# A change to a kernel

A Trainium2 kernel in raw Bass. Each change is traced through the code before it is run; then its result is given, and at the end why.

## The inputs

From the reference program:

~~~python
D_MODEL = 1024
BATCH = 1
SEQ = 2048
DEPTH = 1
CHUNK = 64
D_MIX = D_MODEL
ATTN_WIDTH = D_MIX // 2
HEAD_DIM = 64
N_HEADS = ATTN_WIDTH // HEAD_DIM
N_KV_HEADS = 2
GQA_GROUP = N_HEADS // N_KV_HEADS
WINDOW = 128
WINDOW_CHUNKS = WINDOW // CHUNK
ROPE_THETA = 500000.0
ROPE_DIM = HEAD_DIM // 4
POOL_WIDTH = D_MIX - ATTN_WIDTH
POOL_WINDOWS = (2, 4, 8, 16)
POOL_GROUP = POOL_WIDTH // len(POOL_WINDOWS)
KV_WIDTH = N_KV_HEADS * HEAD_DIM
IN_COLS = ATTN_WIDTH + 2 * KV_WIDTH + POOL_WIDTH
N_EXPERTS = 128
EXPERT_DIM = 256
TOP_K = 8
N_EXPERT_GROUPS = 8
TOPK_GROUPS = 4
ROUTED_SCALE = 2.5
SHARED_DIM = EXPERT_DIM
EXPERT_BLOCK = 128
EPS = 1e-6
N_MOD = 6
kernel_name = "hybrid_swa_sink_pool_moe_adaln_block"
_drawn_inputs = setup_inputs
def setup_inputs(seed: int = 0) -> dict:
    key = jax.random.key(seed)
    ks = jax.random.split(key, 24)
    nrm = lambda k, shape, s: jax.random.normal(k, shape, jnp.float32) * s
    L, D, E, F = DEPTH, D_MODEL, N_EXPERTS, EXPERT_DIM
    x = nrm(ks[0], (BATCH, SEQ, D), 1.0)
    c = nrm(ks[1], (BATCH, D), 1.0)
    offs = jax.random.randint(ks[2], (BATCH, 1), 0, 4096, dtype=jnp.int32)
    positions = (offs + jnp.arange(SEQ, dtype=jnp.int32)[None, :]).astype(jnp.int32)
    return {
        "x": x,
        "c": c,
        "positions": positions,
        "ada_w": nrm(ks[3], (L, D, N_MOD * D), 0.5 * D ** -0.5),
        "ada_b": nrm(ks[4], (L, N_MOD * D), 0.02),
        "norm1_g": 1.0 + nrm(ks[5], (L, D), 0.02),
        "w_in": nrm(ks[6], (L, D, IN_COLS), D ** -0.5),
        "attn_sinks": nrm(ks[7], (L, N_HEADS), 0.5),
        "pool_w": nrm(ks[8], (L, len(POOL_WINDOWS), POOL_GROUP, POOL_GROUP), POOL_GROUP ** -0.5),
        "pool_scale": 1.0 + nrm(ks[9], (L, POOL_WIDTH), 0.1),
        "w_out": nrm(ks[10], (L, D_MIX, D), D_MIX ** -0.5),
        "norm2_g": 1.0 + nrm(ks[11], (L, D), 0.02),
        "w_router": nrm(ks[12], (L, D, E), D ** -0.5),
        "router_bias": nrm(ks[13], (L, E), 0.01),
        "w_gate_e": nrm(ks[14], (L, E, D, F), D ** -0.5),
        "w_up_e": nrm(ks[15], (L, E, D, F), D ** -0.5),
        "w_down_e": nrm(ks[16], (L, E, F, D), F ** -0.5),
        "w_sh_gate": nrm(ks[17], (L, D, SHARED_DIM), D ** -0.5),
        "w_sh_up": nrm(ks[18], (L, D, SHARED_DIM), D ** -0.5),
        "w_sh_down": nrm(ks[19], (L, SHARED_DIM, D), SHARED_DIM ** -0.5),
        "final_g": 1.0 + nrm(ks[20], (D,), 0.02),
    }
def setup_inputs(seed=0):
    import zlib
    import numpy as np
    out = dict(_drawn_inputs(seed))
    spreads = {}
    factors = {'norm1_g': 3.485, 'attn_sinks': 200.0, 'final_g': 26.835}
    for name, (base, spread) in spreads.items():
        noise = np.random.default_rng([zlib.crc32(name.encode()), seed]).standard_normal(out[name].shape)
        drawn = base * np.exp(spread * noise) if base else spread * noise
        out[name] = __import__('jax').numpy.asarray(drawn.astype(out[name].dtype))
    for name, factor in factors.items():
        out[name] = (out[name] * factor).astype(out[name].dtype)
    return out
~~~

## The kernel

This version passes the check below. Parts that the changes do not touch are left out, as marked.

~~~python
import concourse.bass as bass
from concourse import mybir
from contextlib import ExitStack
import numpy as np
P = 128
T = 2048
D = 1024
KD = D // P
NT = T // P
HD = 64
NH = 8
QW = NH * HD
# ... lines 13 to 32 left out
DVE_PER_TILE = 40
# ... lines 34 to 44 left out
EDGE = 16
# ... lines 46 to 83 left out
    def link(self, ins):
        ins.then_inc(self.sem, 1)
        self.n += 1
        self.wait()
# ... lines 88 to 92 left out
def build(nc, A, out):
# ... lines 94 to 97 left out
    with ctx:
# ... lines 99 to 111 left out
        ident = C("ident")
# ... lines 113 to 118 left out
        A1, B1, A2, B2 = (arena[:, 20480 + n * D:20480 + (n + 1) * D] for n in range(4))
# ... lines 120 to 129 left out
        S = arena[:, 33792:44672]
# ... lines 131 to 138 left out
        xin = take(D)
        xn = xin
# ... lines 141 to 169 left out
        NPC = 5
# ... lines 171 to 174 left out
        cb = arena[:, 32768:33792].rearrange("p (k n) -> p k n", k=KD)
        mod_b = arena[:, 38912:40448].rearrange("p (q n) -> p q n", q=3)
# ... lines 177 to 179 left out
        gain = arena[:, 41472:41984]
        smallc = sb("smallc", [P, 256])
        col = lambda n, w=1: smallc[:, n:n + w]
        ssq1, v1, l1, y1, t1, r1 = (col(n) for n in range(6))
# ... lines 184 to 197 left out
        recb = sb("recb", [P, 4], i32)
        tab = arena[0:1, 46208:46208 + NTABS * P].bitcast(i32)
        nu_i = sb("nu_i", [1, 1], i32)
        rec = sb("rec", [P, UNROLL, 2], i32)
# ... lines 202 to 217 stand in the diff
            w_g w_u w_d v_cg a_cd xg_r0 xg_r1 xg_r2 xg_r3 xg_used gu_done eg_done h_ready hT_p hT_a xgT_a xgT_v y_done y_v added
            f_add f_in0 f_in1 f_in2 f_in3 f_in4 f_sq f_v f_ln f_y f_out f_st f_g f_go f_ch""".split()
        s = {n: sem(n) for n in names}
        def W8(eng, name, val):
# ... lines 222 to 224 left out
        def settle(eng):
            eng.sem_inc(s["settled"], 1)
        def ok(j):
            return not isinstance(j, int) or 0 <= j < NT
        def tiles(eng, step, chain=None, per_tile=0, between={}):
            for i in range(-2, 2):
                step(i)
                if i in between:
                    between[i]()
            if chain:
                n0 = chain.n
            with eng.Fori(2, 14) as i:
                if chain:
                    chain.base, chain.n = eng.snap(i * per_tile + (n0 - 2 * per_tile)), 0
                step(i)
                if chain:
                    assert chain.n == per_tile, ("per tile", chain.n)
            if chain:
                chain.base, chain.n = 0, n0 + 12 * per_tile
            for i in range(14, 18):
                step(i)
                if i in between:
                    between[i]()
# ... lines 248 to 294 left out
        def _(sp):
            sp.dma_start(smallc[:, 0:KD], A["c"][0, :].rearrange("(k p) -> p k", p=P)).then_inc(s["c_vec"], 16)
            sp.dma_start(sinkb[:, :], A["attn_sinks"][0:1, :].to_broadcast([P, NH])).then_inc(s["c_pos"], 16)
            sp.dma_start(pos_i[:, :], A["positions"][0, :].rearrange("(t p) -> p t", p=P)).then_inc(s["c_pos"], 16)
            sp.dma_start(xin, A["x"][0][0:P, :]).then_inc(s["s_xin"], 16)
            ada_w = A["ada_w"][0].rearrange("(k p) n -> k p n", p=P)
            ada_b = A["ada_b"][0:1, :].rearrange("a (q j n) -> a q j n", q=3, j=4)
            def piece(m):
                q, k = m // KD, m % KD
                W8(sp, "p_pc", m - NPC + 1)
                sp.dma_start(pieces[m % NPC], ada_w[k][:, PCW * q:PCW * (q + 1)]).then_inc(s[f"c_pc{m % NPC}"], 16)
            b0, b1 = AT["band0"][0], AT["bandp"][0] + AT["bandp"][1]
            sp.dma_start(cst[:, b1:NCONST], A["consts"][:, b1:NCONST]).then_inc(s["c_cst"], 16)
            for m in range(NPC):
                piece(m)
            sp.dma_start(cst[:, 0:b0], A["consts"][:, 0:b0]).then_inc(s["c_cst"], 16)
            w_in = A["w_in"][0].rearrange("(c k p) n -> c p k n", p=P, k=2)
            for c in range(4):
                sp.dma_start(WRAW[:, 2 * c * IN:2 * (c + 1) * IN].rearrange("p (k n) -> p k n", k=2), w_in[c]).then_inc(s[f"c_win{c}"], 16)
            sp.wait_ge(s["v_fill"], 1)
# ... lines 315 to 321 stand in the diff
            sp.dma_start(pscale[:, :], A["pool_scale"][0, :].rearrange("(g d) -> d g", d=P)).then_inc(s["c_wt"], 16)
            sp.dma_start(rbias[:, :], A["router_bias"][0:1, :].to_broadcast([P, E])).then_inc(s["c_rest"], 16)
            sp.dma_start(cst[:, b0:b1], A["consts"][:, b0:b1]).then_inc(s["c_band"], 16)
            sp.wait_ge(s["c_win2"], 16)
            for m in range(KD, KD + NPC):
                piece(m)
            sp.wait_ge(s["z_rec"], 2)
            quarters = rec_tab[0:E * T, :].rearrange("(e h t) a -> h e (t a)", e=E, h=4)
            for n in range(4):
                sp.dma_start(quarters[n], pad_rec).then_inc(s["z_fill"], 16)
            sp.dma_start(rec_tab[E * T:E * T + P, :].rearrange("(p t) a -> p (t a)", p=1), pad_rec[0:1, 0:2 * P]).then_inc(s["z_fill"], 16)
            sp.wait_ge(s["p_xT"], 1)
            sp.dma_start(xin, A["x"][0][P:2 * P, :]).then_inc(s["s_xin"], 16)
            for m in range(KD + NPC, 2 * KD + NPC):
                piece(m)
            wo = A["w_out"][0]
            sp.dma_start(wpf, wo[512:1024, :].rearrange("(j p) n -> p j n", p=P)).then_inc(s["c_wp"], 16)
            sp.wait_ge(s["p_xT"], 2)
            sp.dma_start(xin, A["x"][0][2 * P:3 * P, :]).then_inc(s["s_xin"], 16)
            for m in range(2 * KD + NPC, NPIECE):
                piece(m)
            sp.wait_ge(s["p_pc"], NPIECE - 2)
            sp.dma_start(w_out[0:HD, 0:4, :], wo[0:256, :].rearrange("(j d) n -> d j n", d=HD)).then_inc(s["c_wo0"], 16)
            sp.dma_start(w_out[HD:P, 0:4, :], wo[256:512, :].rearrange("(j d) n -> d j n", d=HD)).then_inc(s["c_wo0"], 16)
            sp.wait_ge(s["p_pc"], NPIECE)
            sp.dma_start(w_rt, A["w_router"][0].rearrange("(p k) n -> p k n", p=P)).then_inc(s["c_rest"], 16)
            def step(i):
                if ok(i + 2) and not (isinstance(i, int) and i <= 0):
                    W8(sp, "p_xT", i + 2)
                    sp.dma_start(xin, rows(A["x"][0], i + 2)).then_inc(s["s_xin"], 16)
                if ok(i - 1):
                    W8(sp, "v_x1", i)
# ... lines 354 to 356 left out
                if ok(i - 1):
                    W8(sp, "v_h2", i)
# ... lines 359 to 361 left out
                if ok(i):
                    W8(sp, "st_h2", 16 * i)
                    W8(sp, "p_h2T", i)
                    if isinstance(i, int) and i == 0:
                        sp.wait_ge(s["v_fold"], 4)
# ... lines 367 to 394 left out
            def first_rows():
                sp.wait_ge(s["v_xn"], NT)
# ... lines 397 to 403 left out
            def modulation_row():
                sp.wait_ge(s["v_sum"], 3)
                for j in range(2):
                    sp.dma_start(g2_tab[:, 512 * j:512 * (j + 1)], mod_b[64 + 32 * j:65 + 32 * j, 2, :]).then_inc(s["g2_st"], 16)
            def gate2():
# ... lines 409 to 411 left out
                sp.wait_ge(s["g2_st"], 32)
                sp.wait_ge(s["p_wo"], NT)
                sp.dma_start(G2, g2_tab[0:1, :].to_broadcast([P, D])).then_inc(s["g2_ld"], 16)
# ... lines 415 to 472 left out
            sp.dma_start(FG, A["final_g"].rearrange("(a n) -> a n", a=1).to_broadcast([P, D])).then_inc(s["f_g"], 16)
# ... lines 474 to 487 left out
        def _(g):
            v = pad_rec.rearrange("p (a b c) -> p a b c", b=P, c=2)
            g.iota(v[:, :, :, 0], pattern=[[0, T // P // 4], [1, P]], base=PAD, channel_multiplier=0).then_inc(s["z_rec"], 1)
            g.memset(v[:, :, :, 1], 0).then_inc(s["z_rec"], 1)
            g.wait_ge(s["z_dve"], 1)
            for n in range(2):
                g.dma_start(acc_tab[2 * T + n:2 * T + n + 1, 0:512], zeros).then_inc(s["added"], 16)
            def step(i):
                if ok(i - 2):
                    W8(g, "v_recs", i - 1)
# ... lines 498 to 501 left out
            g.wait_ge(s["z_fill"], 80)
            tiles(g, step)
# ... lines 504 to 509 left out
            g.memset(arena[:, 34816:34816 + AHEAD * D], 0.0).then_inc(s["z_pool"], 1)
# ... lines 511 to 516 left out
            g.wait_ge(s["z_pool"], 1)
# ... lines 518 to 546 left out
            g.sem_inc(s["f_go"], 1)
        @block.scalar
        def _(act):
            ch = Chain(act, s["a_ch"])
            A_ = nc.scalar.activation
            act.wait_ge(s["c_vec"], 16)
            A_(smallc[:, 8:16], smallc[:, 0:8], ACT.Exp, scale=-1.0).then_inc(s["a_c"], 1)
            act.wait_ge(s["v_trig"], 2)
            A_(trig[:, 0], trig[:, 0], ACT.Sin)
            A_(trig[:, 1], trig[:, 1], ACT.Sin).then_inc(s["a_trig"], 1)
            def w_in_high():
                for k in range(KD):
                    act.wait_ge(s[f"c_win{k // 2}"], 16)
                    nc.scalar.copy(WI[:, k * IN:(k + 1) * IN], WRAW[:, k * IN:(k + 1) * IN]).then_inc(s["a_wi"], 1)
            def step(i):
                if ok(i + 1):
                    W8(act, "p_xT", i + 2)
                    A_(xh[:, 0:4, :], B[2].rearrange("p (a b) -> p a b", a=4), ACT.Copy)
                    A_(xh[:, 4:8, :], B[3].rearrange("p (a b) -> p a b", a=4), ACT.Copy).then_inc(s["a_xT"], 1)
                if ok(i - 1):
                    W8(act, "v_x1", i)
                    ch.link(A_(sq, x1, ACT.Square, accum_out=ssq2))
                    act.sem_inc(s["a_sq2"], 1)
                    W8(act, "v_v2", i)
                    ch.link(A_(l2, v2, ACT.Ln))
                    A_(y2, l2, ACT.Exp, scale=-0.5).then_inc(s["a_y2"], 1)
                if ok(i):
                    W8(act, "v_sub", i + 1)
# ... lines 575 to 577 left out
                    last.then_inc(s["a_exp"], 1)
                if ok(i + 2):
                    W8(act, "s_xin", 16 * i + 48)
                    ch.link(A_(sq, xin, ACT.Square, accum_out=ssq1))
                    act.sem_inc(s["a_sq1"], 1)
# ... lines 583 to 588 stand in the diff
                    A_(qk[:, 8:10, :], B[5][:, 0:P].rearrange("p (a b) -> p a b", a=2), ACT.Copy).then_inc(s["a_qk"], 1)
                if ok(i):
                    W8(act, "p_bd", i + 1)
                    A_(xh[:, 4:8, :], B[7].rearrange("p (a b) -> p a b", a=4), ACT.Copy).then_inc(s["a_mh"], 1)
                if ok(i + 1):
                    if ok(i):
                        ch.link(A_(uP, uC, ACT.Copy))
                    A_(uC[:, 0:256], B[5][:, 256:512], ACT.Copy)
                    A_(uC[:, 256:512], B[6][:, 0:256], ACT.Copy).then_inc(s["a_u"], 1)
                    if isinstance(i, int) and i == -1:
                        act.wait_ge(s["p_pw"], 1)
                        A_(poolwT, B[7].rearrange("p (a b) -> p a b", a=4), ACT.Copy).then_inc(s["a_pw"], 1)
                    if isinstance(i, int) and i == 0:
                        for j in range(8):
                            act.wait_ge(s["p_po"], j + 1)
                            A_(WHP[:, j // 2, (j % 2) * 512:(j % 2 + 1) * 512], pool_bank(j), ACT.Copy).then_inc(s["a_po"], 1)
                if ok(i - 1):
# ... lines 606 to 615 left out
                    A_(h2T[:, 0:4, :], B[2].rearrange("p (a b) -> p a b", a=4), ACT.Copy)
                    A_(h2T[:, 4:8, :], B[3].rearrange("p (a b) -> p a b", a=4), ACT.Copy).then_inc(s["a_h2T"], 1)
                if ok(i):
                    W8(act, "p_PT", i + 1)
                    A_(PT[:, 0:4, :], B[0].rearrange("p (a b) -> p a b", a=4), ACT.Copy).then_inc(s["a_PT"], 1)
                    if isinstance(i, int) and i == 0:
                        for k in range(2):
                            act.wait_ge(s["v_fold"], k + 1)
                            A_(WHA[:, k, :], waf[:, k, :], ACT.Copy).then_inc(s["a_wh"], 1)
                if ok(i - 1):
# ... lines 626 to 629 left out
                    W8(act, "v_mask", i - 1)
                    A_(scores, B[6][:, 0:E], ACT.Exp, scale=-1.0).then_inc(s["a_rt"], 1)
                if ok(i):
                    W8(act, "p_pv", i + 1)
                    A_(xh[:, 0:2, :], B[0][:, 0:256].rearrange("p (a b) -> p a b", a=2), ACT.Copy)
                    A_(mixf[:, 2:4, :], B[0][:, 256:512].rearrange("p (a b) -> p a b", a=2), ACT.Copy).then_inc(s["a_aT"], 1)
                if ok(i + 1):
                    if ok(i):
                        ch.link(A_(vE[HD:P, :], vC[HD:P, :], ACT.Copy))
                    A_(vE[0:HD, :], B[5][0:HD, P:2 * P], ACT.Copy)
                    A_(vC, B[5][:, P:2 * P], ACT.Copy).then_inc(s["a_v"], 1)
                if ok(i + 1):
                    W8(act, "p_qkT", i + 2)
                    A_(qT, B[6].rearrange("p (a b) -> p a b", a=4), ACT.Copy)
                    if ok(i):
                        ch.link(A_(kb[:, HD:P], kb[:, 3 * HD:4 * HD], ACT.Copy))
                    A_(kb[:, P:2 * P], B[7][:, 0:P], ACT.Copy)
                    A_(kb[:, 0:HD], B[7][:, 0:HD], ACT.Copy).then_inc(s["a_qkT"], 1)
# ... lines 648 to 651 left out
            def shared_hidden(j):
                act.wait_ge(s["sh_hp"], j + 1)
                W8(act, "sh_y", j - 1)
                A_(hTs[j % 2], hidden_bank(j).rearrange("p (a b) -> p a b", a=2), ACT.Copy).then_inc(s["sh_hT"], 1)
            w_in_high()
            act.wait_ge(s["v_wo"], 1)
            tiles(act, step, ch, ACT_PER_TILE)
# ... lines 659 to 666 left out
            def rows_upper():
                A_(xTm[:, 0:4, :], B[2].rearrange("p (a b) -> p a b", a=4), ACT.Copy).then_inc(s["xgT_a"], 1)
            def hidden_T():
                A_(hT, B[6][:, 0:F].rearrange("p (a b) -> p a b", a=2), ACT.Copy).then_inc(s["hT_a"], 1)
# ... lines 671 to 702 left out
            for n, (lo, hi) in enumerate(groups):
# ... lines 704 to 713 left out
        def _(v):
            ch = Chain(v, s["v_ch"])
            V = nc.vector
            link = ch.link
            V.memset(zeros, 0.0).then_inc(s["z_dve"], 1)
            V.memset(gain, 1.0)
            V.memset(mod_b, 0.0).then_inc(s["v_fill"], 1)
            v.wait_ge(s["c_vec"], 16)
# ... lines 722 to 725 left out
            V.tensor_copy(cb, smallc[:, 8:16].unsqueeze(2).to_broadcast([P, KD, P])).then_inc(s["v_cb"], 1)
            v.wait_ge(s["c_pos"], 32)
            v.wait_ge(s["c_cst"], 32)
            link(V.tensor_copy(col(192, NT), pos_i[:, :]))
            ang = trig[:, 1]
            link(V.tensor_tensor(trig[:, 1], col(192, NT).unsqueeze(2).to_broadcast([P, NT, ROT]),
                                 C("inv").unsqueeze(1).to_broadcast([P, NT, ROT]), ALU.mult))
# ... lines 733 to 743 left out
            V.tensor_scalar(turns, turns, LIM, -LIM, ALU.min, ALU.max).then_inc(s["v_trig"], 1)
            V.tensor_scalar(ang, ang, LIM, -LIM, ALU.min, ALU.max).then_inc(s["v_trig"], 1)
            V.tensor_scalar(tri16, C("iota"), C("tok")[:, 0:1], None, ALU.is_gt).then_inc(s["v_c16"], 1)
            V.memset(ones16, 1.0).then_inc(s["v_c16"], 1)
            V.tensor_copy(toki[:, :], C("tok"))
            v.wait_ge(s["a_trig"], 1)
            link(V.tensor_scalar(trig[:, 1, :, 0:8], trig[:, 1, :, 0:8], -1.0, None, ALU.mult))
            V.memset(vE, 0.0)
            V.memset(kb, 0.0)
            link(V.tensor_scalar(base, C("iota"), float(T), None, ALU.mult))
# ... lines 754 to 761 stand in the diff
                    add = V.scalar_tensor_tensor(out=mod_b[gained, q], in0=mod_b[gained, q], scalar=1.0, in1=gain[gained, :], op0=ALU.add, op1=ALU.mult)
                add.then_inc(s["v_sum"], 1)
# ... lines 764 to 780 stand in the diff
                v.wait_ge(s["z_fill"], 80)
                v.wait_ge(s["added"], 32)
            def rstd_begin(ssq, vv, ready, n):
                W8(v, ready[0], n)
                V.tensor_scalar(vv, ssq, 1.0 / D, EPS, ALU.mult, ALU.add).then_inc(s[ready[1]], 1)
            def rstd_end(vv, y, t, r, ready, got, n):
                W8(v, got, n)
                W8(v, ready, n)
                link(V.tensor_tensor(t, y, y, ALU.mult))
# ... lines 790 to 795 stand in the diff
                V.tensor_tensor(hbs.rearrange("t (k p) -> t p k", k=2), egs.rearrange("t (p k) -> t p k", k=2),
                                shared_bank(j)[:, F:2 * F].rearrange("t (p k) -> t p k", k=2), ALU.mult).then_inc(s["sh_h"], 1)
            def shared_out(j):
                v.wait_ge(s["sh_y"], j + 1)
                W8(v, "sh_st", 16 * (j - 1))
                if j == 0:
                    v.wait_ge(s["g2_ld"], 16)
                V.tensor_tensor(yss[j % 2][:, 0:512], B[4], G2[:, 0:512], ALU.mult)
                V.tensor_tensor(yss[j % 2][:, 512:1024], B[5], G2[:, 512:1024], ALU.mult).then_inc(s["sh_ys"], 1)
            def shared(j):
                shared_gated(j)
                shared_out(j - 1)
            def next_rows(i):
                if ok(i + 2):
                    rstd_end(v1, y1, t1, r1, "v_v1", "a_y1", i + 3)
                    W8(v, "p_xT", i + 2)
                    link(V.scalar_tensor_tensor(out=xn, in0=xin, scalar=r1, in1=A1, op0=ALU.mult, op1=ALU.mult))
                    V.tensor_tensor(xn, xn, B1, ALU.add).then_inc(s["v_xn"], 1)
            def attention_low(i):
                W8(v, "a_aT", i + 1)
                V.tensor_tensor(xl[:, 0:2, :], B[0][:, 0:256].rearrange("p (a b) -> p a b", a=2), xhf[:, 0:2, :], ALU.subtract).then_inc(s["v_al"], 1)
            def step(i):
                last_tile = isinstance(i, int) and i == NT
                if ok(i - 1):
# ... lines 820 to 822 left out
                    V.tensor_tensor(x1[:, 512:1024], B[5], xres[:, 512:1024], ALU.add).then_inc(s["v_x1"], 1)
                if ok(i + 1):
                    W8(v, "a_xT", i + 2)
                    V.tensor_tensor(xl[:, 0:4, :], B[2].rearrange("p (a b) -> p a b", a=4), xhf[:, 0:4, :], ALU.subtract)
                    V.tensor_tensor(xl[:, 4:8, :], B[3].rearrange("p (a b) -> p a b", a=4), xhf[:, 4:8, :], ALU.subtract).then_inc(s["v_xl"], 1)
                if ok(i):
# ... lines 829 to 836 left out
                    V.tensor_scalar(sneg, smax, -1.0, None, ALU.mult).then_inc(s["v_sub"], 1)
                    if isinstance(i, int) and i == 0:
                        v.wait_ge(s["c_wt"], 16)
                        v.wait_ge(s["c_wp"], 16)
                        for g_ in range(NPG):
                            V.scalar_tensor_tensor(out=wpf[:, g_, :], in0=wpf[:, g_, :], scalar=pscale[:, g_:g_ + 1], in1=G1, op0=ALU.mult, op1=ALU.mult).then_inc(s["v_sc"], 1)
                if ok(i - 1):
                    rstd_begin(ssq2, v2, ("a_sq2", "v_v2"), i)
# ... lines 845 to 847 left out
                if ok(i - 2):
                    W8(v, "p_rk", i - 1)
                    link(V.tensor_tensor(rk, B[6][:, 0:E], base, ALU.add))
                    V.tensor_tensor(base, base, B[6][:, E:2 * E], ALU.add).then_inc(s["v_rank"], 1)
                if ok(i - 2):
                    W8(v, "st_rec", 128 * (i - 2))
                    link(V.tensor_tensor(tmp, oh, rk.unsqueeze(1).to_broadcast([P, TOPK, E]), ALU.mult))
# ... lines 855 to 858 left out
                    V.tensor_copy(recs[:, :, 0].bitcast(i32), tk.to_broadcast([P, TOPK])).then_inc(s["v_recs"], 1)
                if ok(i - 1):
                    rstd_end(v2, y2, t2, r2, "v_v2", "a_y2", i)
                    W8(v, "v_x1", i)
                    W8(v, "st_x1", 16 * i)
                    W8(v, "st_hT", 16 * (i - 1))
                    link(V.scalar_tensor_tensor(out=tmpf, in0=x1, scalar=r2, in1=A2, op0=ALU.mult, op1=ALU.mult))
                    V.tensor_tensor(h2.rearrange("t (k p) -> t p k", k=KD), tmpf.rearrange("t (p k) -> t p k", k=KD),
# ... lines 867 to 873 stand in the diff
                    link(V.tensor_tensor(sden, sden, sexp, ALU.add))
                    link(V.reciprocal(sinv, sden))
                    V.tensor_tensor(sc, sc, sinv.unsqueeze(2).to_broadcast([P, NH, P]), ALU.mult).then_inc(s["v_P"], 1)
                if isinstance(i, int) and i == -1:
                    next_rows(i)
                if ok(i + 1):
# ... lines 880 to 883 left out
                    V.tensor_tensor(ropeA, qk[:, :, 0:ROT], cosv.to_broadcast([P, NH + 2, ROT]), ALU.mult)
                    V.tensor_tensor(ropeB[:, :, 0:8], qk[:, :, 8:16], sinv_[:, :, 0:8].to_broadcast([P, NH + 2, 8]), ALU.mult)
                    link(V.tensor_tensor(ropeB[:, :, 8:16], qk[:, :, 0:8], sinv_[:, :, 8:16].to_broadcast([P, NH + 2, 8]), ALU.mult))
                    V.tensor_tensor(qk[:, :, 0:ROT], ropeA, ropeB, ALU.add).then_inc(s["v_rope"], 1)
                if ok(i):
                    W8(v, "a_mh", i + 1)
                    V.tensor_tensor(xl[:, 4:8, :], B[7].rearrange("p (a b) -> p a b", a=4), xhf[:, 4:8, :], ALU.subtract).then_inc(s["v_ml"], 1)
                if isinstance(i, int) and i == 0:
                    for j in range(8):
                        v.wait_ge(s["a_po"], j + 1)
                        ns = slice((j % 2) * 512, (j % 2 + 1) * 512)
                        V.tensor_tensor(WLP[:, j // 2, ns], pool_bank(j), WHP[:, j // 2, ns].bitcast(f32), ALU.subtract).then_inc(s["v_po"], 1)
                    v.wait_ge(s["c_wo0"], 32)
                    for k in range(2):
                        V.tensor_tensor(waf[:, k, :], w_out[:, k, :], G1, ALU.mult).then_inc(s["v_fold"], 1)
                if isinstance(i, int) and i == NT - 1:
                    shared_gated(1)
                if ok(i):
                    W8(v, "p_PT", i + 1)
                    V.tensor_copy(PT[:, 4:8, :], B[1].rearrange("p (a b) -> p a b", a=4)).then_inc(s["v_PT"], 1)
                if isinstance(i, int) and i == 0:
                    for k in range(2, 4):
                        V.tensor_tensor(w_out[:, k, :], w_out[:, k, :], G1, ALU.mult).then_inc(s["v_fold"], 1)
                    for k in range(2):
                        v.wait_ge(s["a_wh"], k + 1)
# ... lines 909 to 915 stand in the diff
                if last_tile:
                    shared_out(1)
                    shared_gated(3)
                    shared_out(2)
                    shared(4)
                if ok(i - 1):
                    W8(v, "a_rt", i)
                    W8(v, "c_rest", 32)
# ... lines 924 to 937 left out
                    link(V.tensor_tensor(gsel, C("iotag").unsqueeze(2).to_broadcast([P, NG, TOPG]),
                                         gif[:, 0:TOPG].unsqueeze(1).to_broadcast([P, NG, TOPG]), ALU.is_equal))
# ... lines 940 to 942 left out
                    link(V.tensor_tensor(cv, cv, gm.unsqueeze(2).to_broadcast([P, NG, GE]), ALU.mult))
                    link(V.tensor_tensor(cv, cv, gneg.unsqueeze(2).to_broadcast([P, NG, GE]), ALU.add))
                    settle(v)
                    if last_tile:
                        shared(5)
# ... lines 948 to 953 left out
                    V.tensor_tensor(mask16, choice, repl, ALU.not_equal).then_inc(s["v_c16"], 1)
                    link(V.tensor_copy(eif, ei[:, :]))
                    if isinstance(i, int) and i == 1:
                        v.wait_ge(s["g2_st"], 32)
                    W8(v, "st_hT", 16 * i)
                    link(V.tensor_tensor(oh, C("iota").unsqueeze(1).to_broadcast([P, TOPK, E]),
                                         eif.unsqueeze(2).to_broadcast([P, TOPK, E]), ALU.is_equal))
                    link(V.tensor_tensor(tmp, oh, scores.unsqueeze(1).to_broadcast([P, TOPK, E]), ALU.mult))
                    link(V.tensor_reduce(s8, tmp, AX.X, ALU.add))
                    link(V.tensor_reduce(wsum, s8, AX.X, ALU.add))
                    link(V.reciprocal(winv, wsum))
                    link(V.tensor_scalar(s8, s8, winv, ROUTED_SCALE, ALU.mult, ALU.mult))
                    v.sem_inc(s["v_mask"], 1)
# ... lines 967 to 973 stand in the diff
            link(V.tensor_scalar(nsub, cnt, 1.0 / SUB, 63.0 / 128, ALU.mult, ALU.add))
            link(V.tensor_scalar(nsub, nsub, MAGIC, None, ALU.add))
            link(V.tensor_scalar(nsub, nsub, -MAGIC, 1.0, ALU.add, ALU.max))
            link(V.memset(sg[:, 0:E], 1.0))
            link(V.tensor_tensor_scan(cum, sg[:, 0:E], nsub, 0.0, ALU.mult, ALU.add))
            total, units, first, slot, lc, lq, last, diag = gs[:, 0:1], gs[:, 1:2], gm8[:, 0:4], gm[:, 0:4], gneg[:, 0:4], m8[:, 0:4], eif[:, 0:1], s8[:, 0:1]
            for n in range(4):
                link(V.tensor_tensor(le, cum, C("sub")[:, n:n + 1].to_broadcast([P, E]), ALU.is_le))
# ... lines 982 to 987 left out
            shared(8)
# ... lines 989 to 995 left out
            link(V.tensor_tensor(sg[:, 0:E], cum, ident, ALU.mult))
# ... lines 997 to 1004 left out
            shared(9)
# ... lines 1006 to 1008 left out
            shared(10)
            v.wait_ge(s["e_rec"], 64)
            for h in range(2):
                hs = slice(h * SUB, (h + 1) * SUB)
# ... lines 1013 to 1015 left out
            shared(11)
# ... lines 1017 to 1022 left out
            v.sem_inc(s["y_v"], 1)
# ... lines 1024 to 1038 left out
            shared(12)
            gu_copy(0, 0)
            for j in range(13, NT):
                shared(j)
# ... lines 1043 to 1104 left out
        def _(pe):
            mm, tr = nc.tensor.matmul, nc.tensor.transpose
            pe.wait_ge(s["v_cb"], 1)
            def piece(m, bank):
                k = m % KD
                pe.wait_ge(s[f"c_pc{m % NPC}"], 16 * (m // NPC + 1))
                for j in range(4):
                    last = mm(bank[32 * j:32 * j + 32, :], cb[:, k, 32 * j:32 * j + 32], pieces[m % NPC][:, 512 * j:512 * (j + 1)],
                              start=(k == 0), stop=(k == KD - 1))
                last.then_inc(s["p_pc"], 1)
            def spread(q, banks, rows=4):
# ... lines 1116 to 1128 stand in the diff
                        piece(m, B[0])
                if i == 0:
                    for m in ((16, 17, 18, 19, 20), (21, 22), (23,))[n]:
                        piece(m, B[2])
            gu_view = lambda w: w.rearrange("p (a n) -> p a n", a=2)[:, :, 0:F]
            def shared_gate_up(j, ks):
                bank = shared_bank(j)
                for k in ks:
                    last = mm(bank, xTs[j % 4][:, k, :], gu_view(arena[:, SHS * EW + k * F:SHS * EW + k * F + GUW]), start=(k == 0), stop=(k == KD - 1))
# ... lines 1138 to 1142 left out
            def shared_hidden(j):
                pe.wait_ge(s["sh_h"], j + 1)
                for k in range(2):
                    last = tr(hidden_bank(j)[:, k * P:(k + 1) * P], hbs[:, k * P:(k + 1) * P], ident)
# ... lines 1147 to 1149 left out
            def shared_down(j):
                pe.wait_ge(s["sh_hT"], j + 1)
                W8(pe, "sh_ys", j)
                W8(pe, "v_x1", NT)
                for c in range(2):
                    for k in range(2):
                        at = SHS * EW + GUW + k * D + c * 512
                        last = mm(B[4 + c], hTs[j % 2][:, k, :], arena[:, at:at + 512], start=(k == 0), stop=(k == 1))
                last.then_inc(s["sh_y"], 1)
            def shared(j):
                shared_begin(j)
                if j:
                    shared_hidden(j - 1)
                shared_end(j)
                if j:
                    shared_down(j - 1)
            def shared_first():
                pe.wait_ge(s["w_g"], 16)
                pe.wait_ge(s["w_u"], 16)
                pe.wait_ge(s["v_x1"], NT - 1)
                shared_begin(0)
                shared_end(0)
                pe.wait_ge(s["v_rank"], NT - 2)
# ... lines 1173 to 1187 left out
            def shared_next():
                shared(5)
                shared(6)
            def pool_weights():
                pe.wait_ge(s["a_pw"], 1)
                pe.wait_ge(s["a_exp"], 1)
                for j in range(8):
                    if j == 3:
                        pe.wait_ge(s["v_ml"], 1)
                    pe.wait_ge(s["v_sc"], j // 2 + 1)
                    W8(pe, "v_po", j - 3)
                    mm(pool_bank(j), poolwT[:, j // 2, :], wpf[:, j // 2, (j % 2) * 512:(j % 2 + 1) * 512],
                       start=True, stop=True).then_inc(s["p_po"], 1)
                pe.wait_ge(s["v_po"], 6)
            def out_pool(i, n):
                cs = slice(n * 512, (n + 1) * 512)
                W8(pe, "a_mh", i + 1)
                if isinstance(i, int) and i == 0:
                    pe.wait_ge(s["v_po"], 8)
                for k in range(4, KD):
                    mm(B[4 + n], xh[:, k, :], WHP[:, k - 4, cs], start=(k == 4), stop=False)
                    mm(B[4 + n], xh[:, k, :], WLP[:, k - 4, cs], start=False, stop=False)
                W8(pe, "v_ml", i + 1)
                for k in range(4, KD):
                    mm(B[4 + n], xl[:, k, :], WHP[:, k - 4, cs], start=False, stop=False)
            def out_attention(i, n):
                cs = slice(n * 512, (n + 1) * 512)
                W8(pe, "a_aT", i + 1)
                if isinstance(i, int) and i == 0:
                    pe.wait_ge(s["v_fold"], 4)
                for k in range(2, 4):
                    mm(B[4 + n], mixf[:, k, :], w_out[:, k, cs], start=False, stop=False)
                if isinstance(i, int) and i == 0:
                    pe.wait_ge(s["a_wh"], 2)
                    pe.wait_ge(s["v_wl"], 2)
                for k in range(2):
                    mm(B[4 + n], xh[:, k, :], WHA[:, k, cs], start=False, stop=False)
                    mm(B[4 + n], xh[:, k, :], WLA[:, k, cs], start=False, stop=False)
                W8(pe, "v_al", i + 1)
                for k in range(2):
                    last = mm(B[4 + n], xl[:, k, :], WHA[:, k, cs], start=False, stop=(k == 1))
                return last
            def transposes(banks, src, name):
                for k in range(KD):
                    last = tr(B[banks[k // 4]][:, (k % 4) * P:(k % 4 + 1) * P], src[:, k * P:(k + 1) * P], ident)
# ... lines 1233 to 1240 stand in the diff
                        pe.wait_ge(s["c_pw"], 16)
                        for g_ in range(NPG):
                            last = tr(B[7][:, g_ * P:(g_ + 1) * P], poolw[:, g_, :], ident)
                        last.then_inc(s["p_pw"], 1)
                    if isinstance(i, int) and i == 0:
                        spread(1, (B[1], B[0]))
# ... lines 1247 to 1253 stand in the diff
                        rs = slice(HD * g_, HD * g_ + HD)
                        for c in range(2):
                            last = mm(B[g_][c * HD:(c + 1) * HD, j * P:(j + 1) * P], qT[rs, j, c * HD:(c + 1) * HD],
                                      kb[rs, c * P:(c + 1) * P], start=True, stop=True)
                    last.then_inc(s["p_sc"], 1)
                if ok(i):
                    W8(pe, "a_u", i + 1)
                    W8(pe, "c_band", 16)
                    for g_ in range(NPG):
                        cs, es = slice(g_ * P, (g_ + 1) * P), slice(g_ * EDGE, (g_ + 1) * EDGE)
                        edge, rest = slice(g_ * P, g_ * P + EDGE), slice(g_ * P + EDGE, (g_ + 1) * P)
                        if isinstance(i, int) and i == 0:
                            mm(B[7][:, rest], uC[:, cs], C("band")[:, rest], start=True, stop=True)
                            last = mm(B[7][:, edge], uC[:, cs], C("band0")[:, es], start=True, stop=True)
                        else:
                            mm(B[7][:, cs], uC[:, cs], C("band")[:, cs], start=True, stop=False)
                            last = mm(B[7][:, g_ * P:g_ * P + NEAR], uP[:, cs], C("bandp")[:, g_ * NEAR:(g_ + 1) * NEAR], start=False, stop=True)
                    last.then_inc(s["p_bd"], 1)
                if ok(i - 2):
                    W8(pe, "v_mask", i - 1)
                    W8(pe, "v_c16", i + 1)
                    W8(pe, "v_rank", i - 2)
                    mm(B[6][:, 0:E], tri16, mask16, start=True, stop=True)
                    mm(B[6][:, E:2 * E], ones16, mask16, start=True, stop=True).then_inc(s["p_rk"], 1)
                if ok(i + 1):
                    W8(pe, "a_xT", i + 2)
# ... lines 1280 to 1285 stand in the diff
                        cs = slice(n * 512, n * 512 + w)
                        for k in range(KD):
                            mm(B[4 + n][:, 0:w], xh[:, k, :], w_hi[:, k, cs], start=(k == 0), stop=False)
                            mm(B[4 + n][:, 0:w], xh[:, k, :], w_lo[:, k, cs], start=False, stop=False)
                        if n == 0:
                            W8(pe, "v_xl", i + 2)
                        for k in range(KD):
                            last = mm(B[4 + n][:, 0:w], xl[:, k, :], w_hi[:, k, cs], start=False, stop=(k == KD - 1))
# ... lines 1294 to 1303 left out
                if ok(i - 1):
                    W8(pe, "v_h2", i)
                    transposes((2, 3), h2, "p_h2T")
                if ok(i):
                    W8(pe, "v_P", i + 1)
                    for h in range(NH):
                        last = tr(B[h // 4][:, (h % 4) * P:(h % 4 + 1) * P], sc[:, h, :], ident)
# ... lines 1311 to 1316 left out
                if ok(i - 1):
                    if isinstance(i, int) and i == NT:
                        shared(4)
                    W8(pe, "a_h2T", i)
                    W8(pe, "c_rest", 32)
                    if ok(i + 1):
                        W8(pe, "a_u", i + 2)
                    W8(pe, "v_rank", i - 1)
                    if isinstance(i, int) and i == NT - 1:
                        pe.wait_ge(s["sh_h"], 2)
                    for k in range(KD):
                        last = mm(B[6][:, 0:E], h2T[:, k, :], w_rt[:, k, :], start=(k == 0), stop=(k == KD - 1))
                    last.then_inc(s["p_rt"], 1)
                if ok(i):
                    W8(pe, "a_PT", i + 1)
                    W8(pe, "v_PT", i + 1)
                    W8(pe, "a_v", i + 1)
                    O = B[0].rearrange("p (a b) -> p a b", a=4)
                    for g_ in range(2):
                        for c, vv in ((0, vE), (1, vC)):
                            last = mm(O[g_ * HD:(g_ + 1) * HD, :, c * HD:(c + 1) * HD], vv[:, g_ * HD:(g_ + 1) * HD],
                                      PT[:, 4 * g_:4 * g_ + 4, c * HD:(c + 1) * HD], start=True, stop=True)
                    last.then_inc(s["p_pv"], 1)
                if ok(i + 1):
                    W8(pe, "v_rope", i + 2)
                    if ok(i):
                        W8(pe, "v_ml", i + 1)
                    else:
                        pe.wait_ge(s["a_pw"], 1)
                    W8(pe, "a_rt", i)
                    W8(pe, "a_u", i + 2)
                    for k in range(4):
                        tr(B[6][:, k * P:(k + 1) * P], qkf[:, k * P:(k + 1) * P], ident)
                    last = tr(B[7][:, 0:P], qkf[:, 4 * P:5 * P], ident)
# ... lines 1351 to 1360 left out
            pe.wait_ge(s["v_wo"], 1)
            tiles(pe, step, between={0: lambda: spread(2, (B[3], B[2]), 2), NT - 1: shared_second, NT: shared_next})
            for j in range(7, 10):
                shared(j)
            pe.wait_ge(s["e_off"], 2)
            for c in range(NTABS):
                row = mm(B[6 if c < 4 else 3][0:1, (c % 4) * P:(c % 4 + 1) * P], offf[:, c:c + 1], ident, start=True, stop=True)
            row.then_inc(s["e_row"], 1)
            for j in range(10, 12):
                shared(j)
            pe.wait_ge(s["e_rf"], 1)
            for k in range(2):
                for n in range(2):
                    last = tr(B[2][:, (2 * k + n) * P:(2 * k + n + 1) * P], RK[:, k, n, :], ident)
# ... lines 1375 to 1458 left out
~~~

## The check

Each version is built for the chip and then run in the instruction-level simulator with its race detector on. The run must end, and the outputs must be finite and agree with the reference within bounds. A version can fail by a data race, a semaphore race, a deadlock, NaN or inf, wrong values, a read of memory that it has not written, or a refusal by the build. The simulator fills memory that was never written with NaN and refuses most reads of bytes that still belong to an earlier tile.

## Change 1, to the kernel above

~~~diff
--- before.py
+++ after.py
@@ -202,16 +202,18 @@
         rec_last = sb("rec_last", [P, 2], i32)
         PB = ctx.enter_context(nc.psum_tensor("PB", [P, 8, 512], f32))
         B = [PB[:, n, :] for n in range(8)]
+        def first_bank(n):
+            return B[(1, 6, 5, 4)[n]]
         def pool_bank(j):
             return B[(1, 0, 3, 7)[j % 4]]
         def shared_bank(j):
             return B[5 + j] if j < 2 else B[0 if j % 2 else 7]
         def hidden_bank(j):
             return B[4][:, 0:F] if j == 0 else B[1][:, (j % 2) * F:(j % 2 + 1) * F]
-        names = """c_wt c_cst c_pos c_pc0 c_pc1 c_pc2 c_pc3 c_pc4 c_win0 c_win1 c_win2 c_win3 c_small c_vec c_rest c_bias c_wo0 c_wp c_pw c_band v_fill settled a_wi v_wi v_fold v_xl z_pool z_fill z_rec z_dve
+        names = """c_wt c_cst c_pos c_pc0 c_pc1 c_pc2 c_pc3 c_pc4 c_win0 c_win1 c_win2 c_win3 c_vec c_rest c_bias c_wo0 c_wp c_pw c_band v_fill settled a_wi v_wi v_fold v_xl z_pool z_fill z_rec z_dve
             p_pc p_bc p_xT p_sc p_rk p_proj p_bd p_h2T p_PT p_rt p_pv p_pw p_po p_qkT p_wo
             a_c a_trig a_xT a_exp a_qk a_u a_h2T a_PT a_rt a_v a_aT a_qkT a_sq1 a_y1 a_sq2 a_y2 a_ch
-            v_cb v_sum v_bc v_trig v_wo v_x1 v_sub v_v1 v_v2 v_h2 v_P v_rank v_recs v_rope v_ml v_al v_sc v_po v_wl a_mh a_pw a_po a_wh g2_st g2_ld v_PT v_mask v_xn v_ch v_c16
+            v_cb v_sum bc_out v_trig v_wo v_x1 v_sub v_v1 v_v2 v_h2 v_P v_rank v_recs v_rope v_ml v_al v_sc v_po v_wl a_mh a_pw a_po a_wh g2_st g2_ld v_PT v_mask v_xn v_row0 v_ch v_c16
             s_xin s_xres st_x1 st_h2 st_hT st_rec
             sh_x0 sh_x1 sh_x2 sh_x3 sh_gu sh_eg sh_h sh_hp sh_hT sh_y sh_ys sh_st
             e_off e_row e_tab e_rec e_rf e_rT v_rec v_rec_last
@@ -315,7 +317,7 @@
             for j in range(4):
                 sp.dma_start(mod_b[32 * j:32 * j + 1], ada_b[:, :, j, :]).then_inc(s["c_bias"], 16)
                 src = A["norm2_g"] if j < 2 else A["norm1_g"]
-                sp.dma_start(gain[32 * j:32 * j + 1, :], src[0:1, 512 * (j % 2):512 * (j % 2 + 1)]).then_inc(s["c_small"], 16)
+                sp.dma_start(gain[32 * j:32 * j + 1, :], src[0:1, 512 * (j % 2):512 * (j % 2 + 1)]).then_inc(s["c_bias"], 16)
             for m in range(NPC, KD):
                 piece(m)
             sp.dma_start(poolw, A["pool_w"][0].rearrange("g c d -> c g d")).then_inc(s["c_pw"], 16)
@@ -583,6 +585,12 @@
                     W8(act, "v_v1", i + 3)
                     ch.link(A_(l1, v1, ACT.Ln))
                     A_(y1, l1, ACT.Exp, scale=-0.5).then_inc(s["a_y1"], 1)
+                    if isinstance(i, int) and i == -2:
+                        for n in range(4):
+                            dst = A1 if n < 2 else B1
+                            act.wait_ge(s["p_bc"], n + 1)
+                            act.wait_ge(s["v_row0"], n + 1)
+                            A_(dst[:, (n % 2) * 512:(n % 2 + 1) * 512], first_bank(n), ACT.Copy).then_inc(s["bc_out"], 1)
                 if ok(i + 1):
                     W8(act, "p_proj", i + 2)
                     A_(qk[:, 0:8, :].rearrange("p (j g) d -> p g j d", g=2), B[4].rearrange("p (g j d) -> p g j d", g=2, j=4), ACT.Copy)
@@ -754,8 +762,7 @@
             v.sem_inc(s["v_wo"], 1)
             def modulation_sum(q, acc, gained):
                 v.wait_ge(s["p_pc"], KD * (q + 1))
-                v.wait_ge(s["c_bias"], 64)
-                v.wait_ge(s["c_small"], 64)
+                v.wait_ge(s["c_bias"], 128)
                 add = V.tensor_tensor(mod_b[:, q], acc, mod_b[:, q], ALU.add)
                 if gained:
                     link(add)
@@ -764,17 +771,12 @@
             def modulation_rows(q, banks, dst):
                 for j in range(2 * len(dst)):
                     v.wait_ge(s["p_bc"], 4 * q + j + 1)
-                    V.tensor_copy(dst[j // 2][:, (j % 2) * 512:(j % 2 + 1) * 512], banks[j % len(banks)]).then_inc(s["v_bc"], 1)
+                    V.tensor_copy(dst[j // 2][:, (j % 2) * 512:(j % 2 + 1) * 512], banks[j % len(banks)]).then_inc(s["bc_out"], 1)
             def w_in_low(ks):
                 for k in ks:
                     v.wait_ge(s["a_wi"], k + 1)
                     hi, lo = (WI[:, n * KD * IN + k * IN:n * KD * IN + (k + 1) * IN] for n in range(2))
                     V.tensor_tensor(lo, WRAW[:, k * IN:(k + 1) * IN], hi.bitcast(f32), ALU.subtract).then_inc(s["v_wi"], 1)
-            w_in_low(range(0, 6))
-            modulation_sum(0, B[0], slice(64, 128))
-            modulation_rows(0, (B[1], B[2], B[3], B[4]), (B1, A1))
-            def last_low():
-                w_in_low(range(6, KD))
             def second_third():
                 modulation_sum(1, B[0], None)
                 modulation_rows(1, (B[1], B[0]), (G1, B2))
@@ -790,6 +792,25 @@
                 link(V.tensor_tensor(t, t, vv, ALU.mult))
                 link(V.tensor_scalar(t, t, -0.5, 1.5, ALU.mult, ALU.add))
                 link(V.tensor_tensor(r, t, y, ALU.mult))
+            w_in_low(range(KD))
+            rstd_begin(ssq1, v1, ("a_sq1", "v_v1"), 1)
+            rstd_end(v1, y1, t1, r1, "v_v1", "a_y1", 1)
+            modulation_sum(0, B[0], slice(64, 128))
+            for n in range(4):
+                cs = slice((n % 2) * 512, (n % 2 + 1) * 512)
+                v.wait_ge(s["p_bc"], n + 1)
+                if n < 2:
+                    last = V.scalar_tensor_tensor(out=xn[:, cs], in0=xin[:, cs], scalar=r1, in1=first_bank(n), op0=ALU.mult, op1=ALU.mult)
+                    if n == 1:
+                        link(last)
+                else:
+                    last = V.tensor_tensor(xn[:, cs], xn[:, cs], first_bank(n), ALU.add)
+                if n != 1:
+                    last.then_inc(s["v_row0"], 1)
+                else:
+                    v.sem_inc(s["v_row0"], 1)
+            v.wait_ge(s["v_row0"], 4)
+            v.sem_inc(s["v_xn"], 1)
             def shared_gated(j):
                 v.wait_ge(s["sh_eg"], j + 1)
                 W8(v, "sh_hp", j)
@@ -867,7 +888,7 @@
                                     B2.rearrange("t (p k) -> t p k", k=KD), ALU.add).then_inc(s["v_h2"], 1)
                 if isinstance(i, int) and i == NT - 1:
                     shared_gated(0)
-                if ok(i + 2):
+                if ok(i + 2) and not (isinstance(i, int) and i == -2):
                     rstd_begin(ssq1, v1, ("a_sq1", "v_v1"), i + 3)
                 if ok(i):
                     W8(v, "a_exp", i + 1)
@@ -909,7 +930,7 @@
                         V.tensor_tensor(WLA[:, k, :], waf[:, k, :], WHA[:, k, :].bitcast(f32), ALU.subtract).then_inc(s["v_wl"], 1)
                 if isinstance(i, int) and i == 0:
                     attention_low(i)
-                if not (isinstance(i, int) and i == -1):
+                if not (isinstance(i, int) and i < 0):
                     next_rows(i)
                 if ok(i) and not (isinstance(i, int) and i == 0):
                     attention_low(i)
@@ -967,7 +988,7 @@
             def last_third():
                 modulation_sum(2, B[2], slice(0, 64))
                 modulation_rows(2, (B[3], B[2]), (A2,))
-            tiles(v, step, ch, DVE_PER_TILE, between={-2: last_low, -1: second_third, 0: last_third, NT: lambda: shared(6)})
+            tiles(v, step, ch, DVE_PER_TILE, between={-1: second_third, 0: last_third, NT: lambda: shared(6)})
             shared(7)
             cnt, nsub, cum, le = rk, scores, choice, repl
             link(V.scalar_tensor_tensor(out=cnt, in0=C("iota"), scalar=-float(T), in1=base, op0=ALU.mult, op1=ALU.add))
@@ -1116,13 +1137,20 @@
                 pe.wait_ge(s["v_sum"], q + 1)
                 for j in range(rows):
                     if len(banks) < 4 and j >= 2:
-                        pe.wait_ge(s["v_bc"], 4 * q + j - 1)
+                        pe.wait_ge(s["bc_out"], 4 * q + j - 1)
                     mm(banks[j % len(banks)], ident[:, 32 * j:32 * j + 1].to_broadcast([P, P]), mod_b[:, q],
                        start=True, stop=True).then_inc(s["p_bc"], 1)
+            def keep_busy(n):
+                for _ in range(n):
+                    mm(B[7], cb[:, 0, :], cb.rearrange("p k n -> p (k n)")[:, 0:512], start=True, stop=True)
+            busy = {NPC - 1: 10, NPC: 1, NPC + 1: 1, KD - 1: 2}
             for m in range(KD):
                 piece(m, B[0])
+                keep_busy(busy[m] if m in busy else 0)
             pe.wait_ge(s["c_cst"], 32)
-            spread(0, (B[1], B[2], B[3], B[4]))
+            pe.wait_ge(s["v_sum"], 1)
+            for n, j in enumerate((2, 3, 0, 1)):
+                mm(first_bank(n), ident[:, 32 * j:32 * j + 1].to_broadcast([P, P]), mod_b[:, 0], start=True, stop=True).then_inc(s["p_bc"], 1)
             def between_products(i, n):
                 if i == -1:
                     for m in ((8, 9, 10, 11), (12, 13), (14, 15))[n]:
@@ -1233,8 +1261,8 @@
                 last.then_inc(s[name], 1)
             def step(i):
                 if ok(i + 1):
-                    if isinstance(i, int) and i in (-1, 1):
-                        pe.wait_ge(s["v_bc"], 4 if i < 0 else 10)
+                    if isinstance(i, int) and i == 1:
+                        pe.wait_ge(s["bc_out"], 10)
                     W8(pe, "v_xn", i + 2)
                     transposes((2, 3), xn, "p_xT")
                     if isinstance(i, int) and i == -1:
@@ -1247,7 +1275,7 @@
                 if ok(i):
                     W8(pe, "a_qkT", i + 1)
                     if isinstance(i, int) and i == 0:
-                        pe.wait_ge(s["v_bc"], 8)
+                        pe.wait_ge(s["bc_out"], 8)
                     settle(pe)
                     for h in range(NH):
                         g_, j = h // 4, h % 4
@@ -1280,6 +1308,7 @@
                     W8(pe, "v_x1", i)
                     if isinstance(i, int) and i == -1:
                         pe.wait_ge(s["v_wi"], KD)
+                        pe.wait_ge(s["bc_out"], 4)
                     for n, w in ((0, 512), (1, 512), (2, 256)):
                         if n == 2:
                             W8(pe, "v_rank", i - 1)
~~~

### Trace

1. Hunks in order.
- Names: `first_bank(n)` gives B[1], B[6], B[5], B[4]; `c_small` goes; `v_bc` becomes `bc_out`; `v_row0` is new.
- SP: the four `gain` loads now increment `c_bias`.
- ACT, step -2: four PSUM copies into A1/B1, waiting on `p_bc` and `v_row0`, incrementing `bc_out`.
- DVE, modulation: `modulation_sum` waits `c_bias` 128; `modulation_rows` increments `bc_out`; the old opening calls and `last_low` go.
- DVE, row 0: all of `w_in_low`, the rstd of tile 0, `modulation_sum(0)` and tile 0's `xn` now stand before `tiles`.
- DVE, step: `rstd_begin` is skipped at -2, and the later `next_rows` for i < 0.
- DVE, `tiles` call: the `between` entry for -2 goes.
- PE: `keep_busy` writes B[7]; the first spread is reordered; waits are renamed or moved; a wait `bc_out` 4 is added before the projections.

2. `c_bias`: can 128 be met before all data lands? SP issues four `mod_b` and four `gain` loads, 8 x 16 = 128, and the only printed wait is for 128. Per the Trainium skill's DMA page only the full count shows that data landed, and the full count of all eight is what is awaited. The destinations are filled before `v_fill`, which SP awaits. No printed use of `c_small` is left.

3. Row to bank mapping. The old spread sent j=0,1 to B1 and j=2,3 to A1. The new loop `enumerate((2, 3, 0, 1))` gives n=0: j=2, B[1]; n=1: j=3, B[6]; n=2: j=0, B[5]; n=3: j=1, B[4]. ACT uses `dst = A1 if n < 2 else B1` with half n % 2: A1 low, A1 high, B1 low, B1 high. DVE multiplies at n=0,1 and adds at n=2,3. `slice(64, 128)` puts the gain on rows 64 and 96, which are j=2,3. The values agree.

4. Do the engines deadlock before step -1? DVE awaits `a_wi` 1 to 8. ACT runs `w_in_high` first, and its loads are issued by SP without a wait on these. ACT then awaits `v_wo`, which DVE raises before `w_in_low`. ACT step -2 awaits `s_xin` 16, squares, and raises `a_sq1`. DVE `rstd_begin(..., 1)` meets it and raises `v_v1` to 1; ACT awaits i + 3 = 1 and raises `a_y1`; `rstd_end` passes. DVE then awaits `p_pc` 8. PE's eight pieces need only `v_cb` and the loads; pieces 5 to 7 are reloaded after `p_pc` 1 to 3. `v_sum` 1 frees PE's four matmuls, `p_bc` frees DVE, and `v_row0` frees ACT. Every link points to something issued earlier, so there is no cycle.

5. The `xn` arithmetic in place (`xn = xin`). Can ACT's Square still be reading `xin`? DVE awaited `a_y1`, which follows the linked Square. Is r1 visible? `link(V.tensor_tensor(r, t, y, ALU.mult))` waits for it. At n=0 columns 0:512 are written, with `v_row0` 1 on completion. At n=1 columns 512:1024 are written and linked, then `sem_inc` makes 2. The vector page says DRAIN does not make a same-engine read-after-write safe, so n=2 reading n=0's output needs a wait; the link at n=1 waits on the later instruction of a FIFO engine, so both halves are complete. After n=3, `v.wait_ge(s["v_row0"], 4)` precedes the `v_xn` increment. PE's transposes await `v_xn` 1. Each operation has one PSUM input and an SBUF output, which is legal.

6. PSUM sharing between DVE and ACT. ACT reads bank n only after `v_row0` reaches n + 1. Count 1 comes only from n=0, count 2 from a `sem_inc` after the chain wait, and 3 and 4 from completions in order. While ACT copies B[1], DVE may read B[6]: different banks. PE's matmuls go to four different banks, each read after its own `p_bc`. No bank is touched by two engines at once.

7. `bc_out` now has two incrementing engines. Could PE's wait for 5 be met by a mixture? ACT gives 1 to 4. DVE's first is in `second_third`, after `p_bc` 5; PE's fifth matmul is `spread(1, ...)` in step 0, behind `pe.wait_ge(s["bc_out"], 4)` in step -1. So all of ACT's increments precede any of DVE's. Spread 1 waits 5 and 6, step 0 waits 8, step 1 waits 10: 4 + 4 + 2 = 10. The counts hold.

8. Banks reused at step -1. The transposes into B[2] and B[3] lost their wait for 4, but the first spread no longer uses these banks. The projections write B[4], B[5] and B[6] after the new wait for 4. Spread 1 writes B[1] later still. Pieces 8 to 15 start in B[0] after PE awaited `v_sum` 1, which follows DVE's read of B[0].

9. A1/B1 are now written by ACT; is DVE's first read of them ordered? `next_rows(-1)` runs `rstd_end(..., 2)`, awaiting `a_y1` 2, raised by ACT in step -1 after the four copies in its FIFO; step -1 also opened with `a_xT` 1, again after them. The overwrite itself comes after `v_row0`, hence after all of `w_in_low`, so an overlap of A1 with WRAW would be covered too.

10. Counts in `tiles`. `v_xn`: one manual, then `next_rows` for i = -1 (its own call) and 0 to 13, 16 = NT. The exclusion `i < 0` blocks a second call at -1. `rstd_begin` runs at -1 with n=2. DVE links before the loop: moved, not changed in the per-tile body, and `n0` is taken at run of the builder, so `DVE_PER_TILE` stands.

11. `keep_busy`: B[7] is written with start and stop, 128 x 512 from `cb`, complete after `v_cb`. Nobody reads B[7] before PE's own `poolw` transposes or later matmuls overwrite it. Flattening `cb` restores its contiguous 1024 columns; 512 fp32 is one bank. Its dtype pairing is `cb` with `cb`. `B[0]`'s open accumulation lies in another bank, so the zero region does not touch it.

12. Earlier writes of small columns. v1, t1 and r1 lie in columns 1, 4 and 5 of `smallc`, which held `c`. Exp on ACT read 0:8 long before, and DVE's own uses (lines left out) precede `v_cb`. ACT's ssq1 still comes after `v_wo`. `w_in_low(6..7)` earlier than before writes the low half of WI; the placement lines are left out, but `w_lo` is live for all tiles while pieces run to 23, so those two cannot share.

13. Weighing. No fault was found. The riskiest new access is DVE's read of ACT-written A1/B1 in `next_rows(-1)`, closed by `W8(v, got, n)` with `a_y1` 2; next is the shared `bc_out`, closed by PE's wait for 4. The forecast is a pass, with the left-out placement lines as the remaining doubt.

Verdict before the run: it passes the check (chance of passing: 87 in 100).

### Result

The version passed the check. It also gave the right result on a Trainium2 chip.

## Why change 1 passed

A near version failed with a data race:

~~~text
PsumBankConflict: PSUM bank conflict (core 0): Activation READ(PB) and the earlier DVE READ(PB) both use PSUM bank 1, partitions 0-31, and nothing orders them: the earlier instruction is DVE instruction #41 and engine Activation is only synchronized with DVE instructions through #40.
[cut]
~~~

From that version to this one (the hunks that bear on the fault; 2 others are left out):

~~~diff
--- before.py
+++ after.py
@@ -211,8 +211,8 @@
         def hidden_bank(j):
             return B[4][:, 0:F] if j == 0 else B[1][:, (j % 2) * F:(j % 2 + 1) * F]
-        names = """c_wt c_cst c_pos c_pc0 c_pc1 c_pc2 c_pc3 c_pc4 c_win0 c_win1 c_win2 c_win3 c_small c_vec c_rest c_bias c_wo0 c_wp c_pw c_band v_fill settled a_wi v_wi v_fold v_xl z_pool z_fill z_rec z_dve
+        names = """c_wt c_cst c_pos c_pc0 c_pc1 c_pc2 c_pc3 c_pc4 c_win0 c_win1 c_win2 c_win3 c_vec c_rest c_bias c_wo0 c_wp c_pw c_band v_fill settled a_wi v_wi v_fold v_xl z_pool z_fill z_rec z_dve
             p_pc p_bc p_xT p_sc p_rk p_proj p_bd p_h2T p_PT p_rt p_pv p_pw p_po p_qkT p_wo
             a_c a_trig a_xT a_exp a_qk a_u a_h2T a_PT a_rt a_v a_aT a_qkT a_sq1 a_y1 a_sq2 a_y2 a_ch
-            v_cb v_sum bc_out v_trig v_wo v_x1 v_sub v_v1 v_v2 v_h2 v_P v_rank v_recs v_rope v_ml v_al v_sc v_po v_wl a_mh a_pw a_po a_wh g2_st g2_ld v_PT v_mask v_xn v_ch v_c16
+            v_cb v_sum bc_out v_trig v_wo v_x1 v_sub v_v1 v_v2 v_h2 v_P v_rank v_recs v_rope v_ml v_al v_sc v_po v_wl a_mh a_pw a_po a_wh g2_st g2_ld v_PT v_mask v_xn v_row0 v_ch v_c16
             s_xin s_xres st_x1 st_h2 st_hT st_rec
             sh_x0 sh_x1 sh_x2 sh_x3 sh_gu sh_eg sh_h sh_hp sh_hT sh_y sh_ys sh_st
@@ -590,4 +590,5 @@
                             dst = A1 if n < 2 else B1
                             act.wait_ge(s["p_bc"], n + 1)
+                            act.wait_ge(s["v_row0"], n + 1)
                             A_(dst[:, (n % 2) * 512:(n % 2 + 1) * 512], first_bank(n), ACT.Copy).then_inc(s["bc_out"], 1)
                 if ok(i + 1):
@@ -806,5 +806,10 @@
                 else:
                     last = V.tensor_tensor(xn[:, cs], xn[:, cs], first_bank(n), ALU.add)
-            last.then_inc(s["v_xn"], 1)
+                if n != 1:
+                    last.then_inc(s["v_row0"], 1)
+                else:
+                    v.sem_inc(s["v_row0"], 1)
+            v.wait_ge(s["v_row0"], 4)
+            v.sem_inc(s["v_xn"], 1)
             def shared_gated(j):
                 v.wait_ge(s["sh_eg"], j + 1)
~~~

Tile 0's opening reads each first-spread bank twice, on two engines. DVE uses `first_bank(n)` as its single PSUM operand for `xn`, and ACT copies the same bank into A1 or B1. `p_bc` orders both after the PE write, but does not order the two reads. The Trainium skill's PSUM page states the rule: ScalarE and VectorE may not access one bank × quadrant at the same time, two reads included.

The line that keeps it right is `act.wait_ge(s["v_row0"], n + 1)`. DVE raises `v_row0` with `then_inc` on completion at n = 0, 2 and 3. At n = 1 it uses `sem_inc` after the linked multiply has been waited for. So ACT's copy n follows DVE's read n, while DVE may already be in the next bank.

The near version had `p_bc` alone before the copy. Its message names an Activation READ and an earlier DVE READ in bank 1 with nothing ordering them. Bank 1 is `first_bank(0)`, so DVE #41 is likely the n = 0 `scalar_tensor_tensor`. The differing lines add exactly the missing edge. The row's end still holds: DVE waits for `v_row0` 4 before raising `v_xn`, which PE's transposes await.

The trace in hindsight. The forecast was right. Step 6 decided it: "ACT reads bank n only after `v_row0` reaches n + 1" is the edge whose absence stopped the near version. The counts recompute: `bc_out` 4 + 4 + 2 = 10, and `v_xn` 1 + 15 = 16. Step 13 ranked DVE's read of A1/B1 as riskiest; that read is closed by `a_y1` 2, but the near version broke at the double bank read. Step 12 rested on left-out lines: the early DVE uses of `smallc`, and its argument that the low half of WI and the pieces cannot share. The pass in the simulator and the right result on the chip leave no sign of harm there, though the layout itself stays unseen.

To carry over. When a change makes a second engine read a PSUM bank that another engine also reads, check for a wait between the two readers, because a shared wait on the producing matmul does not order them.
